# A change to a kernel

A Trainium2 kernel in Tile. Each change is traced through the code before it is run; then its result is given, and at the end why.

## The inputs

From the reference program:

~~~python
D_MODEL = 1024
BATCH = 1
SEQ = 512
DEPTH = 1
N_META = 16
SSM_WIDTH = D_MODEL // 2
SSM_GROUP = 16
SSM_GROUPS = SSM_WIDTH // SSM_GROUP
SSM_STATE = 64
MLSTM_WIDTH = D_MODEL // 2
MLSTM_HEADS = 4
MLSTM_HEAD_DIM = MLSTM_WIDTH // MLSTM_HEADS
MLSTM_CHUNK = 64
QK_CONV = 4
FFN_DIM = 2816
FFN_CONV = 3
NORM_EPS = 1e-6
PAD_LOG_INPUT_GATE = -1e4
IN_WIDTHS = (SSM_WIDTH, MLSTM_WIDTH, MLSTM_WIDTH, MLSTM_WIDTH, MLSTM_WIDTH, MLSTM_HEADS, MLSTM_HEADS, D_MODEL, D_MODEL)
IN_SPLITS = tuple(int(s) for s in np.cumsum(IN_WIDTHS)[:-1])
N_IN = int(sum(IN_WIDTHS))
HEAD_DIM = 64
N_HEADS = D_MODEL // HEAD_DIM
N_MOBA = N_HEADS // 4
N_FOX = (N_HEADS - N_MOBA) // 2
N_DIL = N_HEADS - N_MOBA - N_FOX
N_ALIBI = N_MOBA + N_DIL
MOBA_BLOCK = 256
MOBA_TOPK = 3
MOBA_QCHUNK = 32
FOX_QBLOCK = 128
DIL_PAIRS = ((128, 1), (512, 4), (2048, 16))
DIL_BLOCK = 128
D_FF = 4 * D_MODEL
QKV_COLS = 3 * D_MODEL
FOX_GATE_COLS = N_FOX * HEAD_DIM
W_MOBA = N_MOBA * HEAD_DIM
EPS = 1e-6
def setup_inputs(seed=0):
    out = dict(first_inputs(seed))
    for name, value in second_inputs(seed + 1).items():
        if name != "x":
            out[name + "_2"] = value
    return out
def setup_inputs(seed=0):
    import zlib
    import numpy as np
    out = dict(_drawn_inputs(seed))
    spreads = {}
    factors = {'g_mix_post': 3.292,
     'ssm_lambda_re': 8.0,
     'b_qk_conv': 4.444,
     'g_head_norm': 3.896,
     'g_ffn_pre': 3.214,
     'g_ffn_post': 4.757,
     'b_ffn_conv': 4.746,
     'attn_norm_2': 5.109,
     'b_forget_2': 3.489,
     'q_gain_2': 8.0,
     'k_gain_2': 8.0,
     'out_gain_2': 6.346,
     'mlp_norm_2': 4.356}
    for name, (base, spread) in spreads.items():
        noise = np.random.default_rng([zlib.crc32(name.encode()), seed]).standard_normal(out[name].shape)
        drawn = base * np.exp(spread * noise) if base else spread * noise
        out[name] = __import__('jax').numpy.asarray(drawn.astype(out[name].dtype))
    for name, factor in factors.items():
        out[name] = (out[name] * factor).astype(out[name].dtype)
    return out
~~~

## The kernel

This version passes the check below. Parts that the changes do not touch are left out, as marked.

~~~python
import math
from contextlib import ExitStack
import numpy as np
import concourse.bass as bass
import concourse.tile as tile
from concourse import mybir
from concourse._compat import with_exitstack
F = mybir.dt.float32
R = mybir.dt.float32r
I32 = mybir.dt.int32
AF = mybir.ActivationFunctionType
OP = mybir.AluOpType
PSUM = bass.MemoryType.PSUM
D = 1024
L = 528
S = 512
HF = 258
EPS = 1e-6
NEG = -1e30
G, NP, GH, NCH = 32, 64, 16, 66
VEC = {}
_n = 0
# ... lines 23 to 30 left out
NVEC = _n
# ... lines 32 to 37 left out
    def cols(a):
        a = a.reshape(-1)
        return a.reshape(-1, 128).T
    vec = np.zeros((128, NVEC), f4)
    def put(name, a):
        b, e = VEC[name]
        vec[: a.shape[0], b : b + a.shape[1]] = a
# ... lines 45 to 67 left out
    def tiles(w):
        k, m = w.shape
        return w.reshape(k // 128, 128, m // 128, 128).transpose(2, 1, 0, 3).reshape(m // 128, 128, k)
# ... lines 71 to 88 left out
    def tok(w):
        return w.reshape(8, 128, 256).transpose(1, 0, 2).reshape(128, 2048)
# ... lines 91 to 107 left out
OUT_SHAPE = (8, 128, S)
class Core:
    def __init__(self, tc, ctx, I, O, dbg=False):
# ... lines 111 to 114 left out
        self.cp = ctx.enter_context(tc.tile_pool(name="const", bufs=1))
        self.wp = ctx.enter_context(tc.tile_pool(name="weights", bufs=2))
        self.xp = ctx.enter_context(tc.tile_pool(name="xn", bufs=1))
        self.sp = ctx.enter_context(tc.tile_pool(name="small", bufs=2))
        self.ones = self.cp.tile([128, 1], F, name="ones")
        nc.vector.memset(self.ones, 1.0)
        self.vec = self.cp.tile([128, NVEC], F, name="vec")
        nc.scalar.dma_start(self.vec, I["vec"])
        warm = self.cp.tile([128, 1], F, name="warm")
        nc.scalar.activation(warm, self.ones, AF.Square)
        self.idn = self.cp.tile([128, 128], F, name="idn")
# ... lines 126 to 128 left out
        self.m4 = self.cp.tile([128, 128], F, name="m4")
        self.mB = self.cp.tile([16, 128], F, name="mB")
# ... lines 131 to 134 left out
        self.xh = self.xp.tile([128, 8, L], R, name="xh")
        self.xl = self.xp.tile([128, 8, L], R, name="xl")
    def dump(self, name, hi, lo=None):
        if not self.dbg or "dbg_" + name not in self.O:
            return
        o = self.O["dbg_" + name]
        self.nc.sync.dma_start(o[0], hi.bitcast(F) if lo is not None else hi)
        if lo is not None:
            self.nc.sync.dma_start(o[1], lo.bitcast(F))
    def v(self, name, c=0, n=1, p=128):
        b = VEC[name][0]
        return self.vec[:p, b + c : b + c + n]
    def split_w(self, src, n, eng=None):
        nc = self.nc
        self.wi += 1
        wp = self.wpx if self.wpx is not None and self.wi % 2 else self.wp
        raw = self.wp.tile([128, 1024], F, name="wr", tag="wr", bufs=3)
        nc.sync.dma_start(raw[:, :n], src)
        hi = wp.tile([128, 1024], R, name="wh", tag="wh", bufs=2)
        nc.scalar.copy(hi[:, :n], raw[:, :n])
        lo = wp.tile([128, 1024], R, name="wl", tag="wl", bufs=2)
        (eng or nc.vector).tensor_sub(lo[:, :n], raw[:, :n], hi[:, :n].bitcast(F))
        return hi.rearrange("p (k m) -> p k m", m=128), lo.rearrange("p (k m) -> p k m", m=128)
    def mm3(self, outs, w, kt, xh, xl, first=True, last=True):
        hi, lo = w
        for k in range(kt):
            for t, (a, x) in enumerate(((hi, xh), (hi, xl), (lo, xh))):
                for p, o in enumerate(outs):
                    self.nc.tensor.matmul(o, a[:, k, :], x(k, p), start=first and k == 0 and t == 0,
                                          stop=last and k == kt - 1 and t == 2)
    def rsqrt(self, v, n, out=None):
        nc, sp = self.nc, self.sp
        i = sp.tile([128, n], I32, name="rs_i", tag=f"rs_i{n}")
        nc.vector.tensor_scalar(i, v.bitcast(I32), 1, None, op0=OP.logical_shift_right)
        nc.vector.tensor_scalar(i, i, -1, 0x5F3759DF, op0=OP.mult, op1=OP.add)
        h = sp.tile([128, n], F, name="rs_h", tag=f"rs_h{n}")
        nc.vector.tensor_scalar_mul(h, v, -0.5)
        y = i.bitcast(F)
        a = sp.tile([128, n], F, name="rs_a", tag=f"rs_a{n}")
        for it in range(3):
# ... lines 175 to 177 left out
            y2 = out if last and out is not None else sp.tile([128, n], F, name="rs_y", tag=f"rs_y{n}")
# ... lines 179 to 181 left out
    def tok_rstd(self, ps, acc, starts, scale=1.0 / D):
        nc, n = self.nc, len(starts)
        for i, a in enumerate(acc):
            self.tok_sum(ps, a, starts, i == 0, i == len(acc) - 1)
        return self.tok_finish(ps, n, scale)
    def tok_sum(self, ps, a, starts, first, last):
        for j, s in enumerate(starts):
            self.nc.tensor.matmul(ps[:, j : j + 1], a[:, s : s + 128], self.ones, start=first and j == 0,
                                  stop=last, skip_group_check=True)
    def tok_finish(self, ps, n, scale=1.0 / D):
        nc = self.nc
        v = self.sp.tile([128, n], F, name="ms", tag=f"ms{n}")
        nc.vector.tensor_scalar(v, ps[:, :n], scale, EPS, op0=OP.mult, op1=OP.add)
        return self.rsqrt(v, n)
    def bcast_cols(self, cols, placed):
        for j, o in placed:
            self.nc.tensor.transpose(o, cols[:, j : j + 1].to_broadcast([128, 128]), self.idn)
    def exp_small(self, x, n):
        nc, sp = self.nc, self.sp
        def t(nm, d=F):
            return sp.tile([128, n], d, name=nm, tag=f"{nm}{n}", bufs=1)
# ... lines 203 to 219 left out
HEADTOK = (14, 270)
def mixer(c):
    nc, tc, I = c.nc, c.tc, c.I
    V, A, P = nc.vector, nc.scalar, nc.gpsimd
    xh, xl = c.xh, c.xl
    with ExitStack() as ctx:
        mp = ctx.enter_context(tc.tile_pool(name="mix", bufs=1))
        pd, pm = c.pd, c.pm
        def dense_ps():
            return pd.tile([128, 2, 512], F, name="d", tag="d")
        def misc():
            return pm.tile([128, 512], F, name="m", tag="m")
        hp = ctx.enter_context(tc.tile_pool(name="heads", bufs=1))
        dr = ctx.enter_context(tc.tile_pool(name="restack", bufs=2, space=bass.MemoryType.DRAM))
        fctx = ctx.enter_context(ExitStack())
        fs = fctx.enter_context(tc.tile_pool(name="front", bufs=1))
        ssm = Ssm(c, hp, fs, misc, dr)
        with tc.tile_pool(name="xin", bufs=7, side="right") as xi:
            xts = []
            for k in range(8):
                xt = xi.tile([128, L], F, name="xt")
# ... lines 241 to 246 left out
            for k in range(8):
                sq = xi.tile([128, L], F, name="sq", tag="sq" if k % 4 else f"acc{k}", bufs=2 if k % 4 else 1)
# ... lines 249 to 254 left out
        rstd = mp.tile([128, L], F, name="rstd")
        rst2 = mp.tile([128, 2, HF], F, name="rst2")
# ... lines 257 to 264 left out
        def proj_full(idx, eng=None):
            w = c.split_w(I["w1"][idx], 1024, eng)
            ps = dense_ps()
            c.mm3([ps[:, 0, :264], ps[:, 1, :264]], w, 8,
                  lambda k, p: xh[:, k, 264 * p : 264 * p + 264], lambda k, p: xl[:, k, 264 * p : 264 * p + 264])
            return ps
        def proj_part(src, n=1024, a=None, b=None):
            w = c.split_w(src, n)
            ps = dense_ps()
            if a is None:
                fa = lambda k, p: xh[:, k, HEADTOK[p] : HEADTOK[p] + HF]
                fb = lambda k, p: xl[:, k, HEADTOK[p] : HEADTOK[p] + HF]
            else:
                fa, fb = (lambda k, p: a[:, k, p]), (lambda k, p: b[:, k, p])
            c.mm3([ps[:, 0, :HF], ps[:, 1, :HF]], w, n // 128, fa, fb)
            return ps
        fs2 = fctx.enter_context(tc.tile_pool(name="front2", bufs=1))
# ... lines 282 to 286 left out
        for m in range(4):
            ps = proj_full(m, P)
            u = fs2.tile([128, 8, NCH], F, name="u", tag="sa", bufs=2)
# ... lines 290 to 309 left out
        bp = bctx.enter_context(tc.tile_pool(name="yb", bufs=1))
        ybh = bp.tile([128, 4, 2, HF], R, name="ybh")
        ybl = bp.tile([128, 4, 2, HF], R, name="ybl")
        cctx = ctx.enter_context(ExitStack())
        ml.cp = cctx.enter_context(tc.tile_pool(name="core", bufs=1))
        ml.consts()
        yctx = ctx.enter_context(ExitStack())
        yp = yctx.enter_context(tc.tile_pool(name="ya", bufs=1, side="right"))
        ya = hp.tile([128, 2, 4, 2, HF], R, name="ya", tag="A17")
        yah, yal = ya[:, 0], ya[:, 1]
        mgh = hp.tile([128, 8, 2, HF], R, name="mgh", tag="B18")
        mgl = [None] * 8
        def glu():
# ... lines 323 to 329 left out
            for m in range(4):
                ps = proj_part(I["wglu"][m], 512, yah, yal)
                sg = yp.tile([128, 2, HF], F, name="sg", tag="sg", bufs=2)
# ... lines 333 to 342 left out
        def merge(m):
            sig = []
            for j in range(2):
                ps = proj_part(I["w1"][20 + 2 * m + j])
                sg = hp.tile([128, 2, HF], F, name=f"sg{j}", tag="sig", bufs=6)
# ... lines 348 to 356 left out
            mgl[m] = hp.tile([128, 2, HF], R, name="mgl", tag="qkv", bufs=8)
# ... lines 358 to 377 left out
        c.x1 = y = c.ctx.enter_context(tc.tile_pool(name="resid", bufs=1, side="right")).tile(
            [128, 8, 2, HF], F, name="x1")
        c.wpx = c.fctx.enter_context(tc.tile_pool(name="fweights", bufs=2, side="right"))
        op = ctx.enter_context(tc.tile_pool(name="merge", bufs=2))
# ... lines 382 to 391 left out
        for m in range(8):
            xr = op.tile([128, 2, HF], F, name="xr", tag="xr", bufs=4)
            for p in range(2):
                nc.sync.dma_start(xr[:, p], I["hT"][m][:, HEADTOK[p] : HEADTOK[p] + HF])
            t = op.tile([128, 2, HF], F, name="pt", tag="pt", bufs=2)
# ... lines 397 to 402 left out
        rr = c.xp.tile([128, 2, HF], F, name="ffn_rstd", tag="rrow")
# ... lines 404 to 411 left out
def weave(gens, side=None, extra=()):
    n = len(gens) - len(extra)
    live, once = list(gens[:n]), list(gens[n:])
    while live or once:
        for g in list(live):
            if next(g, live) is live:
                live.remove(g)
        if side is not None:
            next(side, None)
        if once:
            next(once.pop(0))
class SumSq:
    def __init__(self, c, pool, n, count):
        self.c, self.pool, self.n, self.count, self.k = c, pool, n, count, 0
        self.parts = []
    def add(self, y, a=1):
        c = self.c
        if self.k == 0:
            sq = self.pool.tile([128, self.n], F, name="nacc", tag="nacc", bufs=1)
        else:
            sq = self.pool.tile([128, self.n], F, name="nsq", tag="nsq", bufs=2)
        c.nc.scalar.activation(sq if a == 1 else sq.rearrange("p (a b) -> p a b", a=a), y, AF.Square)
        if self.k in (0, self.count - 1):
            self.parts.append(sq)
        else:
            c.nc.gpsimd.tensor_add(self.parts[0], self.parts[0], sq)
        self.k += 1
class PostNorm(SumSq):
    def __init__(self, c, pool, n, count=8):
        super().__init__(c, pool, n, count)
    def finish(self, ps, outs, scale=1.0 / D):
        c = self.c
        n = self.n
        starts = (0, 128, 256, 384) if n == 512 else (0, 128, 256, 384, 388)
        cols = c.tok_rstd(ps, self.parts, starts, scale)
        if n == 512:
            c.bcast_cols(cols, [(j, outs[0][:, 128 * j : 128 * j + 128]) for j in range(4)])
        else:
            c.bcast_cols(cols, [(0, outs[0][:, 0:128]), (1, outs[0][:, 128:256]), (2, outs[0][:, 256:384])])
            c.bcast_cols(cols, [(j, outs[1][:, s - 256 : s - 128]) for j, s in ((2, 256), (3, 384), (4, 388))])
        return cols
class PreNorm(SumSq):
    def __init__(self, c, pool, n, g):
        super().__init__(c, pool, n, 8)
        self.g = g
    def split(self, k, x):
        c, n = self.c, self.n
        nc = c.nc
        h, l = (t[:, k, :n].rearrange("p (a b) -> p a b", a=2) for t in (c.xh, c.xl))
        nc.scalar.activation(h, x, AF.Copy, scale=c.v(self.g, k))
        nc.vector.scalar_tensor_tensor(l, x, c.v(self.g, k), h.bitcast(F), op0=OP.mult, op1=OP.subtract)
        self.add(x, 2)
    def finish(self, ps, starts):
        return self.c.tok_rstd(ps, self.parts, starts)
class Ssm:
    def __init__(self, c, pool, front, misc, dram):
        self.c, self.ss, self.misc, self.dr = c, front, misc, dram
        self.hp = pool
        ss = front
        self.rb = ss.tile([128, 2, G, GH], F, name="ssm_b", tag="t4", bufs=2)
        self.rc = ss.tile([128, 2, G, GH], F, name="ssm_c")
        self.CA = pool.tile([128, G, 9, GH], F, name="CA", tag="B18")
        self.X = pool.tile([128, NCH, 2, G], F, name="X", tag="A17")
        self.Yi = pool.tile([128, G, NCH], F, name="Yi")
        self.AR = pool.tile([128, 2, G], F, name="AR")
        self.AI = pool.tile([128, 2, G], F, name="AI")
        self.U, self.ws = {}, {}
    def pads(self):
        ss, dram = self.ss, self.dr
        z = ss.tile([GH, 896], F, name="z", tag="t4", bufs=2)
        self.c.nc.vector.memset(z, 0.0)
        self.kd = []
        for i in range(2):
            kd = dram.tile([GH, 1920], F, name="kd", tag=f"kd{i}", bufs=1)
            self.c.nc.scalar.dma_start(kd[:, :896], z)
            self.kd.append(kd)
    def load(self):
        nc, I = self.c.nc, self.c.I
        nc.sync.dma_start(self.rb.rearrange("p a g h -> p a (g h)"), I["ssm"][:, 0:2])
        nc.sync.dma_start(self.rc.rearrange("p a g h -> p a (g h)"), I["ssm"][:, 2:4])
    def t32(self, nm, n=G, dt=F):
        return self.ss.tile([128, n], dt, name=nm, tag=f"sm{n}", bufs=13)
    def coeffs(self):
        c, nc, ss = self.c, self.c.nc, self.ss
        V, A = nc.vector, nc.scalar
# ... lines 497 to 520 left out
        pr = ss.tile([128, 9, G], F, name="pr")
        pi = ss.tile([128, 9, G], F, name="pi")
# ... lines 523 to 526 left out
        for lo, n in ((1, 1), (2, 2), (4, 4)):
# ... lines 528 to 531 left out
            m1 = ss.tile([128, 4, G], F, name="m1", tag="cm", bufs=2)
# ... lines 533 to 535 left out
            m2 = ss.tile([128, 4, G], F, name="m2", tag="cm", bufs=2)
# ... lines 537 to 556 left out
        self.BB1 = ss.tile([128, G, GH], F, name="BB1")
        self.BB2 = ss.tile([128, G, GH], F, name="BB2")
        m3 = ss.tile([128, G, GH], F, name="m3", tag="m34")
        def bc(x):
            return x.unsqueeze(2).to_broadcast([128, G, GH])
# ... lines 562 to 564 left out
        m4 = ss.tile([128, G, GH], F, name="m4", tag="m34")
# ... lines 566 to 570 left out
        self.pis = ss.tile([128, 9, G], F, name="pis")
# ... lines 572 to 576 left out
    def powers(self):
        V = self.c.nc.vector
        t = self.fs2.tile([128, 2, 9, G], F, name="cpow", tag="ws", bufs=2)
        self.prs, self.pin = t[:, 0], t[:, 1]
        for o, x, a in ((self.prs, self.pr, self.c.v("sgn")), (self.pin, self.pi, -1.0)):
            V.tensor_scalar_mul(o.rearrange("p e g -> p (e g)"), x.rearrange("p e g -> p (e g)"), a)
    def table(self, eng, out, tmp, x1, x2, p1, p2, gs, e0, ne):
        n = 8
        shp = [128, n, ne, GH]
        def xb(x):
            return x[:, gs : gs + n].unsqueeze(2).to_broadcast(shp)
        def pb(p):
            return p[:, e0 : e0 + ne, gs : gs + n].rearrange("p e g -> p g e").unsqueeze(3).to_broadcast(shp)
        eng.tensor_tensor(tmp, xb(x2), pb(p2), op=OP.mult)
        eng.tensor_tensor(out, xb(x1), pb(p1), op=OP.mult)
        eng.tensor_tensor(out, out, tmp, op=OP.add)
    def prep(self, m, u, eng):
        c, nc, ss, misc = self.c, self.c.nc, self.ss, self.misc
        V, A, P = nc.vector, nc.scalar, nc.gpsimd
        gs = 8 * m
        U = self.U[m] = self.hp.tile([128, 8, NCH], F, name="U", tag="qkv", bufs=8)
        ud = self.dr.tile([8, 128, NCH], F, name="ud", tag="ud")
        nc.scalar.dma_start(ud.rearrange("r p c -> p r c"), u)
        nc.scalar.dma_start(U.rearrange("p g c -> p (g c)"), ud.rearrange("r (h g) c -> (r h) (g c)", g=8))
        wt = (ss.tile([128, 8, 8, GH], F, name="wt", tag="t4", bufs=2) if eng is V else
              self.fs2.tile([128, 8, 8, GH], F, name="wt", tag="tm", bufs=1))
        tmp = (ss if eng is V else self.fs2).tile([128, 8, 8, GH], F, name="tmp", tag="tt" if eng is V else "kt", bufs=1)
        self.table(eng, wt, tmp, self.BB1, self.BB2, self.pr, self.pis, gs, 0, 8)
        ws = self.fs2.tile([128, 8, 128], F, name="ws", tag="ws", bufs=2)
# ... lines 606 to 612 left out
    def inputs(self, m):
        c, nc, misc = self.c, self.c.nc, self.misc
        A = nc.scalar
# ... lines 616 to 622 left out
            def view(b, e):
                return ps[b:e, : 4 * NCH].rearrange("p (g c) -> p g c", c=NCH)
            def xv(b, e, s):
                return self.X[b:e, :, s, g0 : g0 + 4].rearrange("p c g -> p g c")
# ... lines 627 to 629 left out
    def ctable(self, m):
        tmp = self.ss.tile([128, 8, 9, GH], F, name="tmp", tag="t4", bufs=2)
        self.table(self.c.nc.vector, self.CA[:, 8 * m : 8 * m + 8], tmp, self.rc[:, 0], self.rc[:, 1], self.prs, self.pin,
                   8 * m, 0, 9)
    def kernel(self, m):
        c, nc, ss, misc = self.c, self.c.nc, self.ss, self.misc
        V, A, P = nc.vector, nc.scalar, nc.gpsimd
        gs = 8 * m
        U = self.U[m]
        ca = self.CA[:, gs : gs + 8]
        self.ctable(m)
        kt = self.fs2.tile([GH, 128, 8], F, name="kt", tag="kt", bufs=1)
# ... lines 642 to 648 left out
        dm = self.fs2.tile([GH, GH, 8], F, name="dm")
# ... lines 650 to 654 left out
        tm = self.fs2.tile([128, 128, 8], F, name="tm", tag="tm", bufs=1)
# ... lines 656 to 663 left out
    def recur(self):
        P, X = self.c.nc.gpsimd, self.X
        for k in range(1, NCH - 1):
            a = self.hp.tile([128, 2, G], F, name="ra", tag="ra", bufs=2)
            b = self.hp.tile([128, 2, G], F, name="rb", tag="rb", bufs=2)
            P.tensor_tensor(a, self.AR, X[:, k - 1], op=OP.mult)
            P.tensor_tensor(b, self.AI, X[:, k - 1, ::-1], op=OP.mult)
            P.tensor_tensor(a, a, X[:, k], op=OP.add)
            P.tensor_tensor(X[:, k], a, b, op=OP.add)
    def back(self, yp):
        c, nc, misc = self.c, self.c.nc, self.misc
        V, A = nc.vector, nc.scalar
        yas = yp.tile([128, 4, L], F, name="yas")
        for m in range(4):
            gs = 8 * m
            ys = yp.tile([128, 8, NCH], F, name="ys", tag="ys")
# ... lines 680 to 688 left out
            yt = yp.tile([128, 8, NCH], F, name="yt", tag="yt")
            yd = self.dr.tile([8, 128, NCH], F, name="yd", tag="ud")
# ... lines 691 to 696 left out
class Mlstm:
    TS = (0, 128, 256, 384, 400)
    SS = (0, 128, 256, 384, 512)
    PO = (0, 528, 928, 1200, 1344)
    def __init__(self, c, pool, misc, rstd, proj_full, proj_part, rst2):
        self.c, self.hd, self.misc, self.rstd, self.rst2 = c, pool, misc, rstd, rst2
        self.proj_full, self.proj_part = proj_full, proj_part
        self.ready = {}
    def gates(self, pg):
        c, nc, hd, misc = self.c, self.c.nc, self.hd, self.misc
        V, A, P = nc.vector, nc.scalar, nc.gpsimd
        raw = hd.tile([128, 8, 8], F, name="wgr")
        nc.scalar.dma_start(raw.rearrange("p k m -> p (k m)"), c.I["wg"])
        hi = c.wp.tile([128, 8, 128], R, name="wgh", tag="wh", bufs=2)
# ... lines 711 to 720 left out
        self.f = f = hd.tile([4, L], F, name="f", tag="h2", bufs=3)
        self.li = li = hd.tile([4, L], F, name="li", tag="qkv", bufs=8)
# ... lines 723 to 726 left out
    def rows(self, fs2):
        c, nc, hd, misc = self.c, self.c.nc, self.hd, self.misc
        V, A, P = nc.vector, nc.scalar, nc.gpsimd
        def row(nm):
            return hd.tile([4, L], F, name=nm, tag="h2", bufs=3)
        f, li = (fs2.tile([4, L], F, name=nm, tag="sa", bufs=2) for nm in ("f2", "li2"))
# ... lines 733 to 737 left out
        B = hd.tile([4, L], F, name="B", tag="qkv", bufs=8)
        V.tensor_tensor_scan(B, lf, lf, 0.0, op0=OP.add, op1=OP.bypass)
        V.tensor_sub(li, li, B)
        cm = hd.tile([4, L], F, name="cm")
# ... lines 742 to 752 left out
        self.Ac = hd.tile([128, 5, 4], F, name="Ac")
# ... lines 754 to 756 left out
        self.em = hd.tile([128, 5, 4], F, name="em")
        A.activation(self.em.rearrange("p i h -> p (i h)"), ps[:, 32:52], AF.Exp, scale=-1.0)
    def consts(self):
        c, nc, cp = self.c, self.c.nc, self.cp
        self.Vt = cp.tile([128, 5, 132], F, name="Vt")
        nc.vector.memset(self.Vt[:, :, 128:129], 1.0)
        self.m4, self.mB = c.m4, c.mB
    def conv(self, ps, ch, out):
        c, nc, hd = self.c, self.c.nc, self.hd
        V, A, P = nc.vector, nc.scalar, nc.gpsimd
        cv = hd.tile([128, 3 + L], F, name="cv", tag="h2", bufs=3)
        V.memset(cv[:, :3], 0.0)
        V.tensor_mul(cv[:, 3:].rearrange("p (a b) -> p a b", a=2), ps[:, :, :264],
                     self.rstd.rearrange("p (a b) -> p a b", a=2))
        y = hd.tile([128, L], F, name="cy", tag="h2", bufs=3)
        A.activation(y, cv[:, 3:], AF.Identity, scale=c.v("w_qk", 4 * ch + 3), bias=c.v("b_qk", ch))
        for i in (2, 1, 0):
            V.scalar_tensor_tensor(y, cv[:, i : i + L], c.v("w_qk", 4 * ch + i), y, op0=OP.mult, op1=OP.add)
        A.activation(out, y, AF.Silu)
    def proj(self, h):
        c, nc, hd = self.c, self.c.nc, self.hd
        V, A = nc.vector, nc.scalar
        q = hd.tile([128, L], F, name="q", tag="qkv", bufs=8)
        self.conv(self.proj_full(4 + 4 * h), h, q)
        yield
        k = hd.tile([128, L], F, name="k", tag="qkv", bufs=8)
# ... lines 783 to 785 left out
        v = hd.tile([128, L], F, name="v", tag="qkv", bufs=8)
# ... lines 787 to 790 left out
        sg = hd.tile([128, 2, HF], F, name="so", tag="sig", bufs=6)
# ... lines 792 to 794 left out
    def core(self, h, ybh, ybl):
        c, nc, hd, cp, misc = self.c, self.c.nc, self.hd, self.cp, self.misc
        V, A = nc.vector, nc.scalar
# ... lines 798 to 805 left out
        nb = cp.tile([128, L], F, name="nb", tag="nb", bufs=1)
        nm = cp.tile([128, 640], F, name="nm", tag="nm", bufs=1)
# ... lines 808 to 817 left out
        Pt = cp.tile([128, 1472], F, name="Pt", tag="Pt", bufs=1)
        sc = 128.0 ** -0.5
        for i in range(5):
            s, t0 = self.SS[i], (128 * i if i < 4 else 400)
            n, w = min(128, L - s), L - t0
            d = cp.tile([128, L], F, name="dw", tag="dw", bufs=2)
# ... lines 824 to 843 left out
        msn = hd.tile([128, 5], F, name="msn", tag="c5", bufs=8)
        den = hd.tile([128, 5], F, name="den", tag="c5", bufs=8)
        hb = cp.tile([128, 5, 128], F, name="hb", tag="hb", bufs=1)
# ... lines 847 to 851 left out
        r = hd.tile([128, 5], F, name="rr", tag="c5", bufs=8)
# ... lines 853 to 855 left out
        w2 = hd.tile([128, 5], F, name="w2", tag="c5", bufs=8)
# ... lines 857 to 873 left out
def c_log_sigmoid(c, row, f, n):
    V, A = c.nc.vector, c.nc.scalar
    e, w = row("ls_e"), row("ls_w")
    V.scalar_tensor_tensor(e, f, -1.0, f, op0=OP.mult, op1=OP.min)
    A.activation(e, e, AF.Exp)
    V.tensor_scalar_add(w, e, 1.0)
    V.scalar_tensor_tensor(e, w, -1.0, e, op0=OP.add, op1=OP.subtract)
    A.activation(w, w, AF.Ln)
    V.tensor_sub(w, w, e)
    V.scalar_tensor_tensor(e, f, 0.0, w, op0=OP.min, op1=OP.subtract)
    return e
def res(c, m):
    return c.x1[:, m, :, 2:HF]
def res_update(c, pool, m, y, g, rs, pre):
    V = c.nc.vector
    t = pool.tile([128, S], F, name="ru", tag="ru", bufs=2)
    if g is None:
        V.tensor_add(res(c, m), res(c, m), y.rearrange("p (a b) -> p a b", a=2))
    else:
        V.scalar_tensor_tensor(t, y, c.v(g, m), rs, op0=OP.mult, op1=OP.mult)
        c.nc.gpsimd.tensor_add(res(c, m), res(c, m), t.rearrange("p (a b) -> p a b", a=2))
    if pre is not None:
        pre.split(m, res(c, m))
def ffn(c, rr):
    nc, tc, I = c.nc, c.tc, c.I
    V, A, P = nc.vector, nc.scalar, nc.gpsimd
    xh, xl = c.xh, c.xl
    with ExitStack() as ctx:
        fp = ctx.enter_context(tc.tile_pool(name="ffn", bufs=2))
        pd, pm = c.pd, c.pm
        ah = fp.tile([128, 11, S], R, name="ah", bufs=1)
        al = fp.tile([128, 11, S], R, name="al", bufs=1)
        y = fp.tile([128, 8, S], F, name="fy", bufs=1)
        post = PostNorm(c, fp, S)
        def half(x):
            return lambda k, p: x[:, k, HF * p : HF * p + HF]
        def inner(x):
            return lambda k, p: x[:, k, : 2 * HF].rearrange("p (a b) -> p a b", a=2)[:, :, 2:]
        for ch in range(2):
            for j in range(11):
                f = 11 * ch + j
                w = c.split_w(I["wgu"][f, 0], 1024)
                ps = pd.tile([128, 2, 512], F, name="fg", tag="d")
                c.mm3([ps[:, 0, :HF], ps[:, 1, :HF]], w, 8, half(xh), half(xl))
                gs = fp.tile([128, 2, HF], F, name="gs")
                V.tensor_mul(gs, ps[:, :, :HF], rr)
                a = fp.tile([128, 2, 256], F, name="ga")
# ... lines 921 to 926 left out
                ps = pm.tile([128, 512], F, name="fm", tag="m")
                c.mm3([ps.rearrange("p (a b) -> p a b", a=2)], w, 8, inner(xh), inner(xl))
                t = fp.tile([128, 2, 256], F, name="gt")
# ... lines 930 to 934 left out
            for m in range(8):
                ps = pm.tile([128, 512], F, name="fm", tag="m")
# ... lines 937 to 945 left out
        rs = pm.tile([128, 512], F, name="fm", tag="m")
        post.finish(pm.tile([128, 512], F, name="fm", tag="m"), [rs])
# ... lines 948 to 950 left out
        cols = pre.finish(pm.tile([128, 512], F, name="fm", tag="m"), (0, 128, 256, 384))
        keep_rstd(c, cols, pm.tile([128, 512], F, name="fm", tag="m"))
        c.dump("x1", c.x1[:, :, :, 2:])
def keep_rstd(c, cols, ps):
    V, A = c.nc.vector, c.nc.scalar
    c.rcol = c.cp.tile([128, 4], F, name="rcol")
    c.rcol2 = c.cp.tile([128, 4], F, name="rcol2")
    V.tensor_copy(c.rcol, cols)
    V.tensor_mul(c.rcol2, cols, cols)
    c.rrow = c.xp.tile([128, S], F, name="rrow", tag="rrow")
    c.bcast_cols(cols, [(j, ps[:, 128 * j : 128 * j + 128]) for j in range(4)])
    A.copy(c.rrow, ps)
def attn(c):
    nc, tc, I = c.nc, c.tc, c.I
    V, A, P = nc.vector, nc.scalar, nc.gpsimd
    xh, xl = c.xh, c.xl
    with ExitStack() as ctx:
        ap = ctx.enter_context(tc.tile_pool(name="attn", bufs=2))
        pd = ctx.enter_context(tc.tile_pool(name="apd", bufs=3, space=PSUM))
        po_ = ctx.enter_context(tc.tile_pool(name="apo", bufs=1, space=PSUM))
        pm = ctx.enter_context(tc.tile_pool(name="apm", bufs=2, space=PSUM))
        def dense():
            return pd.tile([128, 512], F, name="ad", tag="ad")
        def scores():
            return pm.tile([128, 512], F, name="as", tag="as", bufs=2)
        def turned():
            return pm.tile([128, 512], F, name="at", tag="at", bufs=2)
        oT = {}
        yh = ap.tile([128, 5, S], R, name="yh", bufs=1)
        yl = ap.tile([128, 5, S], R, name="yl", bufs=1)
        identb = ap.tile([128, 128], mybir.dt.bfloat16, name="identb", bufs=1)
        V.tensor_copy(identb, c.idn)
        maskb = ap.tile([128, 128], mybir.dt.bfloat16, name="maskb", bufs=1)
# ... lines 984 to 986 left out
        qg8 = ap.tile([128, 8], F, name="qg8", bufs=1)
        V.tensor_scalar_mul(qg8, c.v("q_gain", 0, 8), 0.125)
        dr = ctx.enter_context(tc.tile_pool(name="cumrow", bufs=1, space=bass.MemoryType.DRAM))
# ... lines 990 to 1004 left out
        def values(ch):
            pss = [dense(), dense()]
            yield from tokproj(I["wqkv"][ch, 2], pss)
            vv = ap.tile([128, 4, 4, 2, 64], R, name="vv", tag="vv", bufs=2)
            for tt in range(4):
                p = pss[tt // 2][:, 256 * (tt % 2) : 256 * (tt % 2) + 256].rearrange("p (h d) -> p h d", d=64)
                A.activation(vv[:, tt, :, 0], p, AF.Copy, scale=c.rcol[:, tt : tt + 1])
                V.scalar_tensor_tensor(vv[:, tt, :, 1], p, c.rcol[:, tt : tt + 1], vv[:, tt, :, 0].bitcast(F),
                                       op0=OP.mult, op1=OP.subtract)
            vs[ch] = vv
            yield
        def qk(ch, s):
            pss = [dense(), dense()]
            yield from tokproj(I["wqkv"][ch, s], pss)
            ms = c.sp.tile([128, 16], F, name="qms", tag="qms")
            o = ap.tile([128, 4, 256], F, name="qn", tag="qn", bufs=3)
            for b in range(2):
                A.copy(o[:, 2 * b : 2 * b + 2].rearrange("p a b -> p (a b)"), pss[b])
                sq = ap.tile([128, 8, 64], F, name="sq", tag="sq", bufs=1)
                ov = o[:, 2 * b : 2 * b + 2].rearrange("p t (h d) -> p (t h) d", d=64)
                P.tensor_mul(sq, ov, ov)
                V.tensor_reduce(ms[:, 8 * b : 8 * b + 8], sq, axis=mybir.AxisListType.X, op=OP.add)
            w = c.sp.tile([128, 16], F, name="qw", tag="qw")
            V.tensor_mul(w.rearrange("p (t h) -> p t h", h=4), ms.rearrange("p (t h) -> p t h", h=4),
                         c.rcol2.unsqueeze(2).to_broadcast([128, 4, 4]))
            V.tensor_scalar(w, w, 1.0 / 64, EPS, op0=OP.mult, op1=OP.add)
            r = c.rsqrt(w, 16)
            V.tensor_mul(ms.rearrange("p (t h) -> p t h", h=4), r.rearrange("p (t h) -> p t h", h=4),
                         c.rcol.unsqueeze(2).to_broadcast([128, 4, 4]))
            for b in range(2):
                ov = o[:, 2 * b : 2 * b + 2].rearrange("p t (h d) -> p (t h) d", d=64)
                V.tensor_mul(ov, ov, ms[:, 8 * b : 8 * b + 8].unsqueeze(2).to_broadcast([128, 8, 64]))
            qn[ch, s] = o
            yield
        st = {}
        def stacks(pair):
            ch, pr = divmod(pair, 2)
            pq, pk = turned(), turned()
            for s, dst in ((0, pq), (1, pk)):
                for tt in range(4):
                    nc.tensor.transpose(dst[:, 128 * tt : 128 * tt + 128],
                                        qn[ch, s][:, tt, 128 * pr : 128 * pr + 128], c.idn)
            for e in range(2):
                me, ot = (slice(0, 64), slice(64, 128)) if e == 0 else (slice(64, 128), slice(0, 64))
                qs = ap.tile([128, S], R, name="qs", tag="qs", bufs=3)
                kh = ap.tile([128, S], R, name="kh", tag="kh", bufs=3)
                kl = ap.tile([128, S], R, name="kl", tag="kl", bufs=3)
                b = VEC["k_gain"][0] + pair
                g = c.vec[me, b : b + 1]
                A.activation(kh[me], pk[me], AF.Copy, scale=g)
                V.scalar_tensor_tensor(kl[me], pk[me], g, kh[me].bitcast(F), op0=OP.mult, op1=OP.subtract)
                nc.scalar.dma_start(kh[ot].bitcast(F), kh[me].bitcast(F))
                nc.scalar.dma_start(kl[ot].bitcast(F), kl[me].bitcast(F))
                g = qg8[me, pair : pair + 1]
                A.activation(qs[me], pq[me], AF.Copy, scale=g)
                V.scalar_tensor_tensor(qs[ot], pq[me], g, qs[me].bitcast(F), op0=OP.mult, op1=OP.subtract)
                st[2 * pair + e] = qs, kh, kl
        off = (0, 128, 384, 768)
        prob = {}
        def softmax(h):
            qs, kh, kl = st.pop(h)
            fox = 4 <= h < 10
            tab = ap.tile([128, S], F, name="tab", tag="tab", bufs=3)
            if fox:
                nc.sync.dma_start(tab, ncum[h - 4 : h - 3].to_broadcast([128, S]))
            else:
                nc.sync.dma_start(tab, I["tab"][h if h < 4 else h - 6])
            p = ap.tile([128, 1280], F, name="p", tag="p", bufs=3)
            mx = c.sp.tile([128, 4], F, name="mx", tag="mx")
            den = c.sp.tile([128, 4], F, name="den", tag="dn")
            for i in range(4):
                n = 128 * (i + 1)
                ps = scores()
                q = qs[:, 128 * i : n]
                nc.tensor.matmul(ps[:, :n], q, kh[:, :n], start=True, stop=False)
                if fox:
                    nc.tensor.matmul(ps[:, 128 * i : n], identb, maskb, start=False, stop=False,
                                     skip_group_check=True)
                nc.tensor.matmul(ps[:, :n], q, kl[:, :n], start=False, stop=True)
                t = tab[:, :n] if fox else tab[:, 384 - 128 * i :]
                V.tensor_tensor_reduce(out=p[:, off[i] : off[i] + n], in0=ps[:, :n], in1=t, scale=1.0, scalar=-3e38,
                                       op0=OP.add, op1=OP.max, accum_out=mx[:, i : i + 1])
                yield
            V.tensor_scalar_mul(mx, mx, -1.0)
            for i in range(4):
                pi = p[:, off[i] : off[i] + 128 * (i + 1)]
                A.activation(pi, pi, AF.Exp, bias=mx[:, i : i + 1], accum_out=den[:, i : i + 1])
            V.reciprocal(den, den)
            for i in range(4):
                pi = p[:, off[i] : off[i] + 128 * (i + 1)]
                P.tensor_scalar(pi, pi, den[:, i : i + 1], 1.0, op0=OP.mult, op1=OP.mult)
            prob[h] = p
            yield
        def mix(h):
            p = prob.pop(h)
            po = po_.tile([128, 512], F, name="ao", tag="ao")
            pair, e = divmod(h, 2)
            vv = vs[h // 4]
            for j in range(4):
                pt = turned()
                n = 512 - 128 * j
                for i in range(j, 4):
                    nc.tensor.transpose(pt[:, 128 * (i - j) : 128 * (i - j) + 128],
                                        p[:, off[i] + 128 * j : off[i] + 128 * j + 128], c.idn)
                ph = ap.tile([128, S], R, name="ph", tag="ph", bufs=2)
                pl = ap.tile([128, S], R, name="pl", tag="pl" if j else "pl0", bufs=2 if j else 1)
                A.copy(ph[:, :n], pt[:, :n])
                V.tensor_sub(pl[:, :n], pt[:, :n], ph[:, :n].bitcast(F))
                yield
                o, a = po[:, 128 * j :], vv[:, j, h % 4].rearrange("p a d -> p (a d)")
                nc.tensor.matmul(o, a, ph[:, :n], start=j == 0, stop=False, skip_group_check=True)
                if j:
                    nc.tensor.matmul(o, a, pl[:, :n], start=False, stop=False, skip_group_check=True)
                else:
                    last = (o, a, pl)
            nc.tensor.matmul(*last, start=False, stop=True, skip_group_check=True)
            r, f = (slice(64 * x, 64 * x + 64) for x in (e, 1 - e))
            t = ap.tile([128, S], F, name="osum", tag="nsq", bufs=2)
            A.copy(t[r], po[f])
            if e == 0:
                oT[pair] = ap.tile([128, S], F, name="oT", tag="oT", bufs=5)
            V.tensor_add(oT[pair][r], po[r], t[r])
            yield
        def normed(b, n, oh, ol):
            post = PostNorm(c, ap, S, n)
            for j in range(n):
                post.add(oT[b + j])
            rs = turned()
            post.finish(turned(), [rs], 1.0 / (128 * n))
            for j in range(n):
                m = b + j
                o = oT.pop(m)
                V.scalar_tensor_tensor(o, o, c.v("out_gain", m), rs, op0=OP.mult, op1=OP.mult)
                if b == 2:
                    P.tensor_mul(o, o, sig[j])
                A.copy(oh[:, m, :S], o)
                V.tensor_sub(ol[:, m, :S], o, oh[:, m, :S].bitcast(F))
        sig = {}
        def slices(ps, w, kt, a, b, step):
            hi, lo = w
            for k in range(kt):
                for t, (x, y) in enumerate(((hi, a), (hi, b), (lo, a))):
                    nc.tensor.matmul(ps, x[:, k], y[:, k, :S], start=k == 0 and t == 0, stop=k == kt - 1 and t == 2)
                if k % step == step - 1 and k < kt - 1:
                    yield
        def gate(m):
            ps = dense()
            yield from slices(ps, c.split_w(I["wgf"][m], 1024), 8, xh, xl, 2)
            sg = ap.tile([128, S], F, name="sgf", tag="sgf", bufs=3)
            V.tensor_mul(sg, ps, c.rrow)
            A.activation(sg, sg, AF.Sigmoid)
            sig[m] = sg
            yield
        def out_part(m):
            ps = dense()
            yield from slices(ps, c.split_w(I["wo2"][m][:, :640], 640), 5, yh, yl, 2)
            V.tensor_add(res(c, m), res(c, m), ps.rearrange("p (a b) -> p a b", a=2))
            yield
        def forget():
            raw = ap.tile([128, 8, 6], F, name="wfr", bufs=1)
            nc.scalar.dma_start(raw.rearrange("p k m -> p (k m)"), I["wf"])
            hi = c.wp.tile([128, 8, 128], R, name="wfh", tag="wh", bufs=2)
            P.memset(hi.bitcast(F), 0.0)
            A.copy(hi[:, :, :6], raw)
            V.tensor_sub(hi[:, :, 64:70], raw, hi[:, :, :6].bitcast(F))
            ps = dense()
            for k in range(8):
                for x in (xh, xl):
                    nc.tensor.matmul(ps, hi[:, k], x[:, k, :S], start=k == 0 and x is xh, stop=k == 7 and x is xl)
            def row(nm):
                return ap.tile([6, S], F, name=nm, tag="sgf", bufs=3)
            f = row("f2")
            A.copy(f, ps[64:70])
            V.tensor_add(f, f, ps[:6])
            V.tensor_mul(f, f, c.rrow[:6])
            V.tensor_scalar_add(f, f, c.v("b_f2", 0, 1, 6))
            lf = c_log_sigmoid(c, row, f, S)
            cum = row("cum")
            V.tensor_tensor_scan(cum, lf, lf, 0.0, op0=OP.add, op1=OP.bypass)
            V.tensor_scalar_mul(cum, cum, -1.0)
            d = dr.tile([6, S], F, name="ncum")
            nc.scalar.dma_start(d, cum)
            return d
        for g in (qk(0, 0), qk(0, 1), values(0)):
            for _ in g:
                pass
        ncum = forget()
        def fillers():
            for ch in range(1, 4):
                yield from qk(ch, 0)
                yield from qk(ch, 1)
                yield from values(ch)
            for m in range(3):
                yield from gate(m)
            for m in range(8):
                yield from out_part(m)
        fill = fillers()
        def run(g):
            if g is not None:
                next(g, None)
        stacks(0)
        lag = 2
        for h in range(16 + lag):
            sm = softmax(h) if h < 16 else None
            mx = mix(h - lag) if h >= lag else None
            for step in range(6):
                if step < 5:
                    run(sm)
                run(mx)
                if h < 16:
                    run(fill)
            if h % 2 and h < 15:
                stacks((h + 1) // 2)
            if h == 3 + lag:
                normed(0, 2, yh, yl)
            if h == 13:
                normed(2, 3, yh, yl)
        normed(5, 3, xh, xl)
        for _ in fill:
            pass
        pre = PreNorm(c, ap, S, "mlp_norm")
        for m in range(8):
            w = c.split_w(I["wo2"][m][:, 640:], 384)
            ps = dense()
            c.mm3([ps], w, 3, lambda k, p: xh[:, 5 + k, :S], lambda k, p: xl[:, 5 + k, :S])
            V.tensor_add(res(c, m), res(c, m), ps.rearrange("p (a b) -> p a b", a=2))
            if m < 5:
                pre.split(m, res(c, m))
        for m in range(5, 8):
            pre.split(m, res(c, m))
        cols = pre.finish(turned(), (0, 128, 256, 384))
        keep_rstd(c, cols, turned())
        c.dump("x2", c.x1[:, :, :, 2:])
def mlp(c):
    nc, tc, I = c.nc, c.tc, c.I
    V, A, P = nc.vector, nc.scalar, nc.gpsimd
    xh, xl = c.xh, c.xl
    with ExitStack() as ctx:
        fp = ctx.enter_context(tc.tile_pool(name="mlp", bufs=3))
        c.wpx = ctx.enter_context(tc.tile_pool(name="mweights", bufs=2))
        pds = [ctx.enter_context(tc.tile_pool(name=f"mpd{i}", bufs=4, space=PSUM)) for i in range(2)]
        count = iter(range(1000))
        def dense():
            i = next(count)
            return pds[i % 2 if i > 3 else 0].tile([128, 512], F, name="mp", tag="mp")
        ah = fp.tile([128, 16, S], R, name="mah", bufs=1)
        al = fp.tile([128, 16, S], R, name="mal", bufs=1)
        for ch in range(2):
            for j in range(16):
                w = c.split_w(I["wup"][16 * ch + j], 1024)
                ps = dense()
                c.mm3([ps], w, 8, lambda k, p: xh[:, k, :S], lambda k, p: xl[:, k, :S])
                t = fp.tile([128, S], F, name="mt")
                V.scalar_tensor_tensor(t, ps, 0.0, c.rrow, op0=OP.max, op1=OP.mult)
                A.activation(t, t, AF.Square)
                A.copy(ah[:, j], t)
                V.tensor_sub(al[:, j], t, ah[:, j].bitcast(F))
            for m in range(8):
                ps = dense()
                for k0 in (0, 8):
                    w = c.split_w(I["wd2"][ch, m][:, 128 * k0 : 128 * k0 + 1024], 1024)
                    c.mm3([ps], w, 8, lambda k, p: ah[:, k0 + k], lambda k, p: al[:, k0 + k],
                          first=k0 == 0, last=k0 == 8)
                pv = ps.rearrange("p (a b) -> p a b", a=2)
                if ch == 0:
                    V.tensor_add(res(c, m), res(c, m), pv)
                else:
                    t = fp.tile([128, 2, 256], F, name="mo")
                    V.tensor_add(t, res(c, m), pv)
                    nc.sync.dma_start(c.O["out"][m], t.rearrange("p a b -> p (a b)"))
@with_exitstack
def build(ctx, tc, I, O, dbg=False, stages=3):
    c = Core(tc, ctx, I, O, dbg)
    with ExitStack() as c.fctx:
        c.pd = c.fctx.enter_context(tc.tile_pool(name="pd", bufs=2, space=PSUM))
        c.pm = c.fctx.enter_context(tc.tile_pool(name="pm", bufs=4, space=PSUM))
        rr = mixer(c)
        if stages == 1:
            return
        ffn(c, rr)
        c.wpx = None
    if stages == 2:
        return
    attn(c)
    mlp(c)
def kernel(**inputs):
    import concourse.bacc as bacc
    from concourse.bass_utils import run_bass_kernel_spmd
    arrays = layout(inputs)
    nc = bacc.Bacc("TRN2", target_bir_lowering=False, num_devices=1)
    I = {k: nc.dram_tensor(f"in_{k}_dram", v.shape, F, kind="ExternalInput").ap() for k, v in arrays.items()}
    O = {"out": nc.dram_tensor("out_0_dram", OUT_SHAPE, F, kind="ExternalOutput").ap()}
    with tile.TileContext(nc, schedule_with_timeline_sim=True) as tc:
        build(tc, I, O)
    r = run_bass_kernel_spmd(nc, [{f"in_{k}_dram": v for k, v in arrays.items()}], core_ids=[0])
    got = r.results[0]["out_0_dram"]
    return np.ascontiguousarray(got.reshape(D, S).T)[None]
~~~

## The check

Each version is built for the chip and then run in the instruction-level simulator with its race detector on. The run must end, and the outputs must be finite and agree with the reference within bounds. A version can fail by a data race, a semaphore race, a deadlock, NaN or inf, wrong values, a read of memory that it has not written, or a refusal by the build. The simulator fills memory that was never written with NaN and refuses most reads of bytes that still belong to an earlier tile. Tile gives a tile its slot at its first write; tiles of one tag take their slots in the order in which the code first writes them, while other ready work may be reordered; a deadlock over slots is found when the kernel is built.

## Change 1, to the kernel above

~~~diff
--- before.py
+++ after.py
@@ -1203,7 +1203,7 @@
             if g is not None:
                 next(g, None)
         stacks(0)
-        lag = 2
+        lag, done = 2, 0
         for h in range(16 + lag):
             sm = softmax(h) if h < 16 else None
             mx = mix(h - lag) if h >= lag else None
@@ -1211,13 +1211,14 @@
                 if step < 5:
                     run(sm)
                 run(mx)
-                if h < 16:
+                while done < 5.4 * (h + (step + 1) / 6):
                     run(fill)
+                    done += 1
             if h % 2 and h < 15:
                 stacks((h + 1) // 2)
             if h == 3 + lag:
                 normed(0, 2, yh, yl)
-            if h == 13:
+            if h == 15:
                 normed(2, 3, yh, yl)
         normed(5, 3, xh, xl)
         for _ in fill:
~~~

### Trace

1. The diff, in order.
- `lag, done = 2, 0`: adds a Python counter; no buffer is touched.
- `while done < 5.4 * (h + (step + 1) / 6)`: replaces one `run(fill)` per step for h < 16. It paces the emission of `qk`, `values`, `gate` and `out_part`, so it moves reads of `qn`, `vs`, `sig`, `yh`, `yl` and uses of the tags `ad`, `qn`, `vv`, `sgf`.
- `h == 13` becomes `h == 15`: moves `normed(2, 3, yh, yl)`, which reads `oT[2..4]` and `sig[0..2]` and writes `yh`/`yl` at m = 2, 3, 4.

2. Pace. Old: 6 runs per head, so 84 after h=13 and 96 after h=15. New: h=0, step 0 has limit 0.9, giving 1 run. After h=3 the limit is 21.6, giving 22. After h=7 it is 43.2, giving 44. After h=11 it is 64.8, giving 65. After h=13 it is 75.6, giving 76. After h=15 it is 86.4, giving 87.

3. Length of the fillers. `tokproj` is left out; let each `qk` or `values` take N runs. The three chunks then take 9N. `gate` runs `slices` with kt=8, step=2: yields at k=1, 3, 5, plus the last, so 4 runs; three gates take 12. `out_part` has kt=5: yields at k=1, 3, plus the last, so 3 runs.

4. N is bounded by the passing version. Its `normed(2, 3, ...)` after 84 runs reads `sig[2]`, so 9N + 12 <= 84, hence N <= 8. Its `out_part(0)` must not reach k=2 before that call, because `yh[:, 2]` is only written there; at most one run past the gates is allowed, so 9N + 12 >= 83. Only N = 8 fits: gates end exactly at run 84, and `out_part(0)` starts at run 85.

5. Do the consumers of `qn` find their tiles? `stacks(2)` after h=3 needs 2N = 16 of 22 runs. `stacks(4)` after h=7 needs 5N = 40 of 44. `stacks(6)` after h=11 needs 8N = 64 of 65. Each dictionary entry is set before the generator's last yield, so all three lookups succeed.

6. Does `mix` find `vs`? `mix(4)` starts at h=6, with 33 runs already made and 24 needed. `mix(8)` starts at h=10, with 54 made and 48 needed. `mix(12)` starts at h=14, with 76 made and 72 needed. These hold.

7. Does the later norm starve tag `oT` (bufs=5)? Pairs 0 and 1 are popped at h=5. By the end of h=15, `mix(13)` has finished, so pairs 2, 3, 4, 5, 6 are live: five tiles in five slots. Pair 7 is first written by `mix(14)` at h=16, after `normed(2, 3, ...)` has made its last reads of pairs 2 to 4. No slot cycle here. `sig` needs 84 runs; 87 are made, and three `sgf` slots hold three gates.

8. What do runs 85 to 87 emit, and is it still after `normed(2, 3, ...)`? At h=15, step 4, the limit is 5.4 * (15 + 5/6) = 85.5, so `done` reaches 86. At step 5 it reaches 87. The `normed` call stands after the step loop.
- Run 85: `out_part(0)` emits k=0, 1, reading `yh[:, 0]`, `yh[:, 1]` and the `yl` pair; `normed(0, 2, ...)` wrote these at h=5.
- Run 86: k=2, 3, matmuls over `y[:, k, :S]` with y = `yh`, `yl`.
- Run 87: k=4, then `V.tensor_add(res(c, m), ...)`.

9. Who has written `yh[:, 2:5]` by then? The tiles are allocated `[128, 5, S]` with bufs=1. The printed writers are only `A.copy(oh[:, m, :S], o)` and `V.tensor_sub(ol[:, m, :S], ...)` inside `normed`; m=2, 3, 4 comes solely from the call at the end of h=15. Dependencies follow emission order, so these matmuls do not wait for the later copies; the copies become write-after-read. The matmuls read bytes that the tile has never written: fresh SBUF, or leftovers of the closed `mix`/`ffn` pools in the same space.

10. In the old order `normed` came at run 84, directly before run 85, so the reads followed the writes. The new pace leaves three runs too many before the norm at h=15.

11. Weighing: lookups and slots hold. The read of `yh[:, 2]` in `out_part(0)` before its writer is certain on every schedule and is met at the matmul itself, ahead of any NaN or wrong value reaching the output. The omitted `tokproj` does not loosen this, since the passing version fixes its run count. The forecast is a read of unwritten or stale bytes.

Verdict before the run: it reads memory that it has not written, or goes out of bounds (chance of passing: 4 in 100).

### Result

The version read memory that it had not written, or went out of bounds.

~~~text
RuntimeError: Attempt to read data for sbuf tensor yh_8295 (id: 990) accessed memory that's potentially conflicting with
  - ah_5210 (line 904, id: 652)
~~~

## Trying a fix

Steps 8 and 9 hold: `yh_8295` is the `yh` whose block 2 run 86 reads unwritten, over bytes of `ah_5210`. The new `while` line must stop at run 84 until `normed(2, 3, yh, yl)` is emitted; a rate of 5.25 would miss run 64 for `stacks(6)`.

~~~diff
--- before.py
+++ after.py
@@ -1212,5 +1212,5 @@
                     run(sm)
                 run(mx)
-                while done < 5.4 * (h + (step + 1) / 6):
+                while done < min(5.4 * (h + (step + 1) / 6), 84 if h < 16 else 108):
                     run(fill)
                     done += 1
~~~

Run 84 ends the gates at h=15, step 2, so `sig[2]` exists and no `out_part` read precedes the norm. Runs 85 to 88 follow at h=16, step 0. Earlier lookups keep the same pace, with run 64 before `stacks(6)`; the `oT` tag holds exactly five live tiles. The remaining risk is a slot cycle or a left-out line that the first fault hid, which looks small. Chance of passing: 90 in 100.

The patched version passed the check.

The pass confirms that holding the fillers at run 84 until `normed(2, 3, yh, yl)` closes the fault and exposes no second one; the patched version was not run on a chip. "must stop at run 84" is too strict: run 85 reads only blocks 0 and 1. The patch gives up fillers in steps 3 to 5 of h=15. The 108 never binds, since 5.4 · 18 is 97.2. The 84 rests on the left-out `tokproj`.

## Why change 1 failed

The rule comes from the code and the message: a tile slice must be written by an instruction emitted before its reader, because Tile makes a reader wait only for writes that stand before it in program order. Before the change, one filler run per step made `normed(2, 3, yh, yl)` fall exactly between the last gate run and the first `out_part` run. No dependency held that order, only the count. On a chip (not run) the code makes those matmuls use leftover bytes and add the product to the residual, so harm follows.

The trace in hindsight. The forecast was right. Steps 8 and 9 decided it, resting on step 4, and they hold. Step 4 inferred eight runs per generator from the passing version, since `tokproj` is left out; the pass of the patched version, which makes the same 84 runs before the norm, agrees with that count but does not test it further. Step 10 counts one run too many: of its three surplus runs, the first reads only written slices, so two are at fault. Step 1 is wrong to say that the pace moves reads of `qn`, `vs` and `sig`: the fillers write these, and their reads stay where `stacks`, `mix` and `normed` stand. The result settles step 9's open choice between fresh and leftover bytes: the message names `ah`, a leftover of `ffn`.

To carry over. When a change repaces a generator against fixed loop points, count its runs up to each point where it starts reading a shared tile, and check that the call writing those slices is emitted before that run.
